# A change to a kernel

A Trainium2 kernel in raw Bass. Each change is traced through the code before it is run; then its result is given, and at the end why.

## The inputs

From the reference program:

~~~python
D_MODEL = 1024
BATCH = 1
SEQ = 2048
DEPTH = 2
CHUNK = 64
D_MIX = D_MODEL
HEAD_DIM = 64
ATT_WIDTH = D_MIX // 2
ATT_HEADS = ATT_WIDTH // HEAD_DIM
ATT_KV_HEADS = ATT_HEADS // 4
ATT_GROUP = ATT_HEADS // ATT_KV_HEADS
KV_WIDTH = ATT_KV_HEADS * HEAD_DIM
WINDOW = 128
WINDOW_CHUNKS = WINDOW // CHUNK
POOL_WIDTH = D_MIX // 4
POOL_WINDOWS = (2, 4, 8, 16)
POOL_GROUPS = len(POOL_WINDOWS)
POOL_GROUP_DIM = POOL_WIDTH // POOL_GROUPS
RET_WIDTH = D_MIX // 4
RET_HEADS = RET_WIDTH // HEAD_DIM
ROPE_BASE = 10000.0
IN_SIZES = (ATT_WIDTH, KV_WIDTH, KV_WIDTH, POOL_WIDTH, RET_WIDTH, RET_WIDTH, RET_WIDTH, RET_WIDTH)
D_IN = sum(IN_SIZES)
IN_SPLITS = [int(s) for s in np.cumsum(IN_SIZES)[:-1]]
N_EXPERTS = 32
N_EXPERT_GROUPS = 8
EXPERTS_PER_GROUP = N_EXPERTS // N_EXPERT_GROUPS
TOP_K = 2
D_EXPERT = D_MODEL // 2
EPS = 1e-6
kernel_name = "hybrid_swa_pool_retention_grouped_moe"
_drawn_inputs = setup_inputs
def setup_inputs(seed: int = 0) -> dict:
    key = jax.random.key(seed)
    ks = jax.random.split(key, 16)
    f32 = jnp.float32
    n = lambda k, shape, sc: jax.random.normal(k, shape, f32) * sc
    return {
        "x": n(ks[0], (BATCH, SEQ, D_MODEL), 1.0),
        "norm_mix": 1.0 + n(ks[1], (DEPTH, D_MODEL), 0.1),
        "w_in": n(ks[2], (DEPTH, D_MODEL, D_IN), D_MODEL ** -0.5),
        "q_norm": 1.0 + n(ks[3], (DEPTH, HEAD_DIM), 0.1),
        "k_norm": 1.0 + n(ks[4], (DEPTH, HEAD_DIM), 0.1),
        "sinks": n(ks[5], (DEPTH, ATT_HEADS), 0.5),
        "pool_w": n(ks[6], (DEPTH, POOL_GROUPS, POOL_GROUP_DIM, POOL_GROUP_DIM), POOL_GROUP_DIM ** -0.5),
        "pool_scale": 1.0 + n(ks[7], (DEPTH, POOL_WIDTH), 0.1),
        "w_out": n(ks[8], (DEPTH, D_MIX, D_MODEL), 0.5 * D_MIX ** -0.5),
        "norm_ffn": 1.0 + n(ks[9], (DEPTH, D_MODEL), 0.1),
        "router_w": n(ks[10], (D_MODEL, N_EXPERTS), D_MODEL ** -0.5),
        "router_b": n(ks[11], (N_EXPERTS,), 0.01),
        "w_gate": n(ks[12], (DEPTH, N_EXPERTS, D_MODEL, D_EXPERT), D_MODEL ** -0.5),
        "w_up": n(ks[13], (DEPTH, N_EXPERTS, D_MODEL, D_EXPERT), D_MODEL ** -0.5),
        "w_down": n(ks[14], (DEPTH, N_EXPERTS, D_EXPERT, D_MODEL), 0.5 * D_EXPERT ** -0.5),
    }
def setup_inputs(seed=0):
    import zlib
    import numpy as np
    out = dict(_drawn_inputs(seed))
    spreads = {}
    factors = {'sinks': 6.636}
    for name, (base, spread) in spreads.items():
        noise = np.random.default_rng([zlib.crc32(name.encode()), seed]).standard_normal(out[name].shape)
        drawn = base * np.exp(spread * noise) if base else spread * noise
        out[name] = __import__('jax').numpy.asarray(drawn.astype(out[name].dtype))
    for name, factor in factors.items():
        out[name] = (out[name] * factor).astype(out[name].dtype)
    return out
~~~

## The kernel

This version passes the check below. Parts that the changes do not touch are left out, as marked.

~~~python
from contextlib import ExitStack
import numpy as np
import concourse.bass as bass
from concourse import mybir
P = 128
SEQ, D, DEPTH = 2048, 1024, 2
TILES = SEQ // P
DC = D // P
DIN = 2048
HD = 64
QW, KVW, UW, RW = 512, 128, 256, 256
Q0, K0, V0 = 0, QW, QW + KVW
# ... lines 13 to 15 left out
NE, DE = 32, 512
FC = DE // P
NT = 168
WIDTHS = (P,) + (NT,) * 3 + (155,) * 3 + (150,) * 3 + (145,) + (140,) * 3 + (135,) * 3 + (130,) + (P,) * 14
# ... lines 20 to 26 left out
GMAX = max(GROUPS)
PIECE = D // 4
ROUNDS = -(-SEQ // NT)
STRIDE = ROUNDS * NT
PADS = 512
EPS = 1e-6
BIG = 1e30
FIRST = 4096
ARENA = 26440
WINDOWS = (2, 4, 8, 16)
F32 = mybir.dt.float32
I32 = mybir.dt.int32
U32 = mybir.dt.uint32
ALU = mybir.AluOpType
ACT = mybir.ActivationFunctionType
X = mybir.AxisListType.X
CONSTS = {}
# ... lines 44 to 51 left out
def constant_arrays():
    c = np.zeros((P, NCONST), np.float64)
    def put(name, a):
        at, n = CONSTS[name]
# ... lines 56 to 71 left out
    put("slot0", np.tile(STRIDE * np.arange(NE), (P, 1)))
# ... lines 73 to 84 left out
    at = (np.arange(SEQ) % P + 1)[:, None]
    scale = np.concatenate([gamma[None] ** at, gamma[None] ** -at * HD ** -0.5], 1)
# ... lines 87 to 113 left out
def program(nc, x, small, w_in, w_out, w_gate, w_up, w_down, consts_d, rot_d, pads_d, out):
    hrows = nc.dram_tensor("hrows", (SEQ + PADS, D), F32).ap()
    table = nc.dram_tensor("table", (NE * STRIDE, 2), I32).ap()
    hpieces, opieces = (t.rearrange("t (a c) -> (t a) c", a=4) for t in (hrows, out))
    ohalves = out.rearrange("t (k c) -> (t k) c", k=2)
    with ExitStack() as ctx:
        def sb(name, cols, dt=F32):
            return ctx.enter_context(nc.sbuf_tensor(name, [P, cols], dt))
        def sem(name):
            return ctx.enter_context(nc.semaphore(name))
        bank = [ctx.enter_context(nc.psum_tensor(f"bank{i}", [P, 512], F32)) for i in range(8)]
        bA, bB, bC, bD, bE, bF, bIP0, bIP1 = bank
        bIP = [bIP0, bIP1]
        cst = sb("cst", NCONST)
        def const(name, p0=0, p1=P):
            at, n = CONSTS[name]
            return cst[p0:p1, at:at + n]
        ident, before, ones, causal = (const(n) for n in ("ident", "before", "ones", "causal"))
# ... lines 132 to 142 left out
        gffn8 = par[:, 572:580]
# ... lines 144 to 146 left out
        tab = sb("tab", NE * GMAX * 2, I32)[:, :].rearrange("p (i g c) -> p i g c", i=NE, g=GMAX)
        quarter = sb("quarter", GMAX, I32)
        tab0 = sb("tab0", 2, I32)
        row0 = sb("row0", 1, I32)
        order = sb("order", 32, I32)
        chosen = sb("chosen", 1, I32)
        keyed = sb("keyed", 32)
        stat = sb("stat", 64)
# ... lines 155 to 160 left out
        def part(phase, n):
            at = used[phase]
            used[phase] = at + n
            assert used[phase] <= ARENA, used
            return arena[:, at:at + n]
        xf, xq = part("mix", D), part("mix", D)
        xr = [part("mix", D) for _ in range(2)]
        hq, hT = part("mix", D), part("mix", D).rearrange("p (d n) -> p d n", d=DC)
        proj = [part("mix", DIN) for _ in range(2)]
        h2n, h2T = part("mix", D), part("mix", D).rearrange("p (d n) -> p d n", d=DC)
        sq, qn, kn = part("mix", 640), part("mix", 512), part("mix", 256)
        rivals = sq[:, 0:256].rearrange("p (g j k) -> p g j k", g=8, j=4)
        keys, hot_keys, ranks, count = sq[:, 0:32], sq[:, 32:96], sq[:, 96:98], sq[:, 98:102]
        rk = part("mix", 512)
        rtmp = part("mix", 1024).rearrange("p (n h d) -> p n h d", n=4, h=8)
        rt = [part("mix", 512).rearrange("p (n h d) -> p n h d", n=2, h=8) for _ in range(2)]
# ... lines 177 to 193 left out
        mixT = part("mix", D).rearrange("p (d n) -> p d n", d=DC)
        es, sc, bi, losses = (part("mix", 32) for _ in range(4))
        r32, oh1, oh2, pick, slots, junk = (part("mix", 32) for _ in range(6))
# ... lines 197 to 202 stand in the diff
        xT_all = [part("moe", DC * 32 * GMAX) for _ in range(2)]
        sgm_all, hTm_all = (part("moe", FC * NT) for _ in range(2))
        rows0 = xg[0][:, 0:D]
        piece = part("moe", NE * GMAX).bitcast(I32).rearrange("p (i g) -> p i g", i=NE)
        consts_full, pad_rows = sem("consts_full"), sem("pad_rows")
        par_full, wout_full = sem("par_full"), sem("wout_full")
        win_scaled = sem("win_scaled")
        win_full = [sem(f"win_full{n}") for n in range(4)]
        win0_full = [sem(f"win0_full{q}") for q in range(4)]
        xr_full, rt_full = ([sem(f"{n}_full{b}") for b in range(2)] for n in ("xr", "rt"))
        xf_full, xq_full = sem("xf_full"), sem("xq_full")
        x_stored, h_stored, table_clear = sem("x_stored"), sem("h_stored"), sem("table_clear")
        w_full = [[sem(f"w_full{g}{b}") for b in range(2)] for g in range(3)]
# ... lines 216 to 221 stand in the diff
        proj_psum, proj_ready = sem("proj_psum"), sem("proj_ready")
        qk_ready, rope_ready, pe_qkrT = sem("qk_ready"), sem("rope_ready"), sem("pe_qkrT")
        qkT_ready, rT_ready, pe_scores = sem("qkT_ready"), sem("rT_ready"), sem("pe_scores")
        neg_max, exp_done, probs_ready = sem("neg_max"), sem("exp_done"), sem("probs_ready")
        inner_ready, pe_h2T, h2T_ready, pe_router = sem("inner_ready"), sem("pe_h2T"), sem("h2T_ready"), sem("pe_router")
        pe_ykv, kvd_read, ysq_ready, z_ready = sem("pe_ykv"), sem("kvd_read"), sem("ysq_ready"), sem("z_ready")
        exp_gate, silu_ready, yc_ready = sem("exp_gate"), sem("silu_ready"), sem("yc_ready")
        pe_pT, pT_ready, maps_ready, pe_fold, fold_ready = sem("pe_pT"), sem("pT_ready"), sem("maps_ready"), sem("pe_fold"), sem("fold_ready")
# ... lines 230 to 233 left out
        hq_full, pe_parts, h2T_half, r2_ready, sumsq_2, h2n_ready = sem("hq_full"), sem("pe_parts"), sem("h2T_half"), sem("r2_ready"), sem("sumsq_2"), sem("h2n_ready")
# ... lines 235 to 241 left out
        x_turned, xT_ready = sem("x_turned"), sem("xT_ready")
        y_turned, y_scaled = sem("y_turned"), sem("y_scaled")
# ... lines 244 to 252 left out
        def xT_at(b, w):
            return xT_all[b].rearrange("p (n w) -> p n w", n=DC)[:, :, 0:w]
# ... lines 255 to 263 left out
        def wait_alone(e, s, value):
            e.wait_ge(s, value)
            e.sem_inc(passed, 1)
# ... lines 267 to 271 left out
        def experts(run):
            for i in range(NE):
                run(i, i // 2, i % 2, WIDTHS[i])
# ... lines 275 to 278 left out
        def read_rounds(e, l):
            wait_alone(e, rounds_ready, l + 1)
            return e.value_load(rounds[0:1, 0:1], min_val=1, max_val=ROUNDS)
        def rows(t):
            return bass.ds(t * P, P)
        @block.sync
        def _(e):
# ... lines 286 to 288 left out
            with e.Fori(0, DEPTH) as l:
# ... lines 290 to 320 left out
                with e.If(l > 0):
                    load_par()
                    wait_alone(e, x_adds, h0 * 2 + 1)
                    load_pieces(0)
                    load_x(xf, xf_full, 0)
                def rest():
                    load_win(3, 0, DC, win_full[3])
                    e.dma_start(wout[:, :, :], w_out[bass.ds(l, 1)].rearrange(
                        "o (d p) c -> p (o d) c", p=P)).then_inc(wout_full, 16)
                    with e.If(l == 0):
                        wait_alone(e, x_adds, 1)
                        for k in range(PADS // P):
                            e.dma_start(hrows[SEQ + k * P:SEQ + (k + 1) * P, :], h2n).then_inc(pad_rows, 16)
                            e.dma_start(out[SEQ + k * P:SEQ + (k + 1) * P, :], h2n).then_inc(pad_rows, 16)
                    e.dma_start(table.rearrange("(p n) k -> p (n k)", p=P),
                                pads_d.rearrange("(p n) k -> p (n k)", p=P)).then_inc(table_clear, 16)
                def store_x(s, b):
                    t0 = l * TILES + s
                    wait_alone(e, x_new, t0 * 2)
                    e.dma_start(out[rows(s - 1), :], xr[1 - b]).then_inc(x_stored, 16)
                    if s < TILES - 1:
                        wait_alone(e, h2T_ready if s > 1 else hT_ready, t0 - 1 if s > 1 else t0 + 1)
                        wait_alone(e, x_stored, t0 * 16)
                        for a in range(4):
                            e.dma_start(hq[32 * a:32 * a + 32, :].rearrange("p (g c) -> p g c", g=4),
                                        out[rows(s - 1), PIECE * a:PIECE * a + PIECE].rearrange("(g s) c -> s g c", g=4)).then_inc(hq_full, 16)
# ... lines 347 to 359 stand in the diff
                        e.dma_start(rt[b].rearrange("p n h d -> p (n h d)"), rot_d[rows(s), :]).then_inc(rt_full[b], 16)
                        if has_next(s):
                            wait_alone(e, sumsq_f, t0 + 1)
# ... lines 363 to 365 left out
                        if tail:
                            wait_alone(e, x_stored, (t0 - 1) * 16)
# ... lines 368 to 372 left out
                def load_weights(i, b, n=None):
                    for g in range(2):
                        for k, w in enumerate((w_gate, w_up)):
                            src = w[bass.ds(l, 1), bass.ds(i, 1), :, :].rearrange("o u (p d) f -> p (o u d) f", d=DC)
                            e.dma_start(wexp[:, b, g, k * 2048:(k + 1) * 2048].rearrange("p (d f) -> p d f", d=4),
                                        src[:, 4 * g:4 * g + 4, :]).then_inc(w_full[g][b], 16)
                    if n is not None:
                        wait_alone(e, down_done, n + 1)
                    for k in range(2):
                        src = w_down[bass.ds(l, 1), bass.ds(i, 1), k * 256:(k + 1) * 256, :]
                        e.dma_start(wexp[:, b, 2, k * 2048:(k + 1) * 2048].rearrange("p (f c) -> p f c", f=2),
                                    src.rearrange("o u (f p) c -> p (o u f) c", p=P)).then_inc(w_full[2][b], 16)
# ... lines 385 to 396 left out
                R = read_rounds(e, l)
                with e.Fori(0, R) as r:
                    h = e.snap(halves)
                    wait_alone(e, x_adds, h * 2 + 1)
                    def expert(i, half, b, w):
                        n = h * 2 + i
                        wait_alone(e, gu_done, n * 2 + 2)
                        if i == 0:
                            first = e.value_load(order[0:1, 0:1], min_val=0, max_val=NE - 1)
                            slot = e.snap(first * STRIDE + r * w)
                            with e.If(r > 0):
                                load_table0(slot)
                        if i < NE - 1:
                            following = e.value_load(order[0:1, i + 1:i + 2], min_val=0, max_val=NE - 1)
                            load_table(i + 1, e.snap(following * STRIDE + r * WIDTHS[i + 1]), tab_full[(i + 1) % 4])
                        if i == 0:
# ... lines 413 to 419 stand in the diff
                    e.reg_add(halves, halves, NE // 2)
            wait_alone(e, x_adds, e.snap(halves) * 2 + 1)
            e.wait_ge(x_stored, DEPTH * TILES * 16)
            e.wait_ge(h_stored, DEPTH * TILES * 16)
            e.wait_ge(table_clear, DEPTH * 16)
            e.wait_ge(pad_rows, PADS // P * 32)
        @block.gpsimd
        def _(e):
            e.memset(h2n, 0.0)
            for k in range(2):
# ... lines 430 to 437 left out
            e.tensor_copy(tab[:, :, :, 0], const("spare").unsqueeze(1).to_broadcast([P, NE, GMAX]))
            e.drain()
            halves = e.alloc_register("pool_halves")
# ... lines 441 to 446 stand in the diff
                    o = 1 - b
                    if back:
# ... lines 449 to 452 left out
                    if front:
# ... lines 454 to 456 left out
                        dst = rk.rearrange("p (h k d) -> p h k d", h=8, k=2)
# ... lines 458 to 490 left out
                        for ph, total in ((slice(0, 64), sums), (slice(64, P), sums2)):
# ... lines 492 to 495 left out
                            e.tensor_tensor(dT[b][ph], total[ph, :, 16:],
                                            const("per_window", ph.start, ph.stop).unsqueeze(2).to_broadcast([64, 2, P]), ALU.mult)
                        e.drain()
                        e.tensor_tensor(dT[b], dT[b], uT[:, :, 16:], ALU.subtract).then_inc(pool_ready, 1)
# ... lines 500 to 505 stand in the diff
                            e.indirect_dma_start(
                                table, bass.IndirectOffsetOnAxis(ap=sloti[b][:, k:k + 1].bitcast(U32), axis=0),
                                pay[b][:, 2 * k:2 * k + 2], None).then_inc(slots_written, 16)
                        wait_alone(e, slots_written, (t0 - 1) * 32)
                        e.nop().then_inc(slots_free, 1)
                steps(e, step)
                R = read_rounds(e, l)
# ... lines 513 to 519 stand in the diff
                        e.tensor_tensor(piece[:, i, 0:GROUPS[i]], tab[:, i, 0:GROUPS[i], 0], quarter[:, 0:GROUPS[i]], ALU.add)
                        if i == NE - 1:
                            for k in range(2):
                                e.tensor_scalar(piece[:, i, GMAX - 2 + k:GMAX - 1 + k], tab[:, i, GMAX - 1, 0:1], 0.5, float(k), ALU.mult, ALU.add)
# ... lines 524 to 538 stand in the diff
                        if i >= 2:
                            wait_alone(e, x_turned, h * 2 + i - 1)
                        for g in range(GATHERS[i]):
                            e.indirect_dma_start(xg[b][:, g * PIECE:(g + 1) * PIECE], None, hpieces, bass.IndirectOffsetOnAxis(
                                ap=piece[:, i, g:g + 1].bitcast(U32), axis=0)).then_inc(gathered[b], 16)
                    def add(i, b, w):
                        done = turn * TURN_PARTS + sum(PARTS[:i])
                        if i == NE - 1:
                            for k in range(2):
                                wait_alone(e, y_scaled, done + k + 1)
                                e.indirect_dma_start(ohalves, bass.IndirectOffsetOnAxis(
# ... lines 550 to 555 stand in the diff
                                                 ysb[b][:, 0:D], None, compute_op=ALU.add).then_inc(added, 16)
                        else:
# ... lines 558 to 564 left out
                    def expert(i, half, b, w):
                        gather(i, b, w)
                        if i >= 2:
                            add(i - 2, b, WIDTHS[i - 2])
# ... lines 569 to 574 left out
        def _(e):
            halves = e.alloc_register("act_halves")
            e.reg_mov(halves, 0)
            turns = e.alloc_register("act_turns")
# ... lines 579 to 581 left out
            with e.Fori(0, DEPTH) as l:
# ... lines 583 to 603 left out
                def step(s, b, front, back, tail):
# ... lines 605 to 626 left out
                    if back:
                        e.wait_ge(neg_max, t0)
                        for k in range(2):
                            for g in range(4):
                                n = 4 * k + g
                                a(pr[:, k, g], (bC, bD)[k][:, g * P:(g + 1) * P], ACT.Exp, bias=stat[:, 16 + n:17 + n],
                                  scale=1.0, accum_out=stat[:, 24 + n:25 + n])
# ... lines 634 to 648 left out
                    def sumsq_new(s, o):
                        e.wait_ge(x_new, (l * TILES + s) * 2)
                        a(squares, xr[o], ACT.Square, accum_out=stat[:, 4:5]).then_inc(sumsq_2, 1)
                    def h2T_in():
                        e.wait_ge(pe_h2T, l * 2 + s - TILES + 1)
                        a(h2T[:, 4:8], bB[:, :].rearrange("p (d n) -> p d n", d=4), ACT.Copy).then_inc(h2T_half, 1)
                    if tail and not back:
# ... lines 656 to 661 stand in the diff
                            a(ysq[:, k], (bE, bF)[k][:, 256:384].rearrange("p (h e) -> p h e", h=2), ACT.Square)
                        e.drain().then_inc(ysq_ready, 1)
                    if front:
# ... lines 665 to 667 left out
                        a(rfb, bA[:, 384:512], ACT.Copy).then_inc(rfb_ready, 1)
# ... lines 669 to 678 left out
                    if front:
                        e.wait_ge(proj_psum, t0 * 4 + 4)
                        a(proj[b][:, 1536:2048], bIP1[:, :], ACT.Copy, scale=rf[b]).then_inc(proj_ready, 1)
                    if back:
                        e.wait_ge(pe_pv, t0)
                        a(mixT[:, 0:4].rearrange("p j n -> p (j n)"), bF[:, :], ACT.Copy).then_inc(attn_ready, 1)
                        if s == TILES:
                            router()
# ... lines 687 to 700 stand in the diff
                            if i >= 2:
                                e.wait_ge(x_adds, h * 2 + i)
                            for k in range(2):
                                if k == 0:
                                    e.wait_ge(down_half, turn * TURN_ROWS + sum(BY_ROWS[:i + 1]))
                                else:
                                    e.wait_ge(down_done, h * 2 + i + 3)
                                a(ysb[b][:, 512 * k:512 * k + 512], (bF, bIP0)[k][:, :], ACT.Copy,
                                  scale=weight.bitcast(F32)).then_inc(y_scaled, 1)
                            e.drain().then_inc(y_turned, 1)
# ... lines 711 to 715 left out
                    def expert(i, half, b, w):
                        n = h * 2 + i
                        sgm = at_width(sgm_all, w)
                        if i > 0:
                            y_scale(i - 1, 1 - b)
                        e.wait_ge(gu_done, n * 2 + 5)
                        a(sgm[:, 0:2], bC[:, 0:3 * w].rearrange("p (k n) -> p k n", n=w)[:, 0::2], ACT.Silu).then_inc(silu_done, 1)
                        a(sgm[:, 2], gu_at(2, 0, w), ACT.Silu).then_inc(silu_done, 1)
                        e.wait_ge(gu_done, n * 2 + 6)
                        a(sgm[:, 3], gu_at(3, 0, w), ACT.Silu).then_inc(silu_done, 1)
# ... lines 726 to 730 left out
        def _(e):
# ... lines 732 to 757 left out
            def bc(ap, shape):
                return ap.to_broadcast(shape)
# ... lines 760 to 764 left out
            with e.Fori(0, DEPTH) as l:
# ... lines 766 to 769 left out
                v.tensor_copy(base[:, :], const("slot0"))
# ... lines 771 to 776 left out
                e.wait_ge(x_adds, e.snap(halves) * 2 + 1)
                hT_of(0)
                norm_front(l, 0, 0)
                def norm_2(s, o):
                    t0 = l * TILES + s
# ... lines 782 to 787 stand in the diff
                        e.wait_ge(h_stored, (t0 - 1) * 16)
                    v.tensor_scalar(h2n, xr[o], stat[:, 5:6], None, ALU.mult).then_inc(h2n_ready, 1)
                def add_x(s, o, k):
                    e.wait_ge(pe_oproj, (l * TILES + s - 1) * 2 + k + 1)
# ... lines 792 to 794 left out
                    v.tensor_tensor(xr[o][:, cols], xr[o][:, cols], bIP[k][:, :], ALU.add).then_inc(x_new, 1)
                def step(s, b, front, back, tail):
# ... lines 797 to 831 left out
                        e.drain().then_inc(neg_max, 1)
                    if tail and s != TILES:
# ... lines 834 to 839 stand in the diff
                        e.wait_ge(exp_gate, t0)
                        v.tensor_scalar(eg, eg, 1.0, None, ALU.add)
# ... lines 842 to 844 left out
                        v.tensor_tensor(sg, eg, proj[o][:, RG0:RG0 + RW], ALU.mult).then_inc(silu_ready, 1)
# ... lines 846 to 967 left out
                def place(l, s, b, bank=bE):
# ... lines 969 to 973 left out
                    e.drain()
# ... lines 975 to 980 stand in the diff
                    v.tensor_tensor_reduce(junk, oh2, slots, 1.0, 0.0, ALU.mult, ALU.add, slotf[:, 1:2])
# ... lines 982 to 987 stand in the diff
                    v.scalar_tensor_tensor(out=r32, in0=junk, scalar=32.0, in1=const("place32"), op0=ALU.mult, op1=ALU.add)
# ... lines 989 to 991 left out
                    v.scalar_tensor_tensor(out=junk, in0=r32, scalar=ranks[:, 0:1], in1=const("place32"),
# ... lines 993 to 999 stand in the diff
                    v.tensor_copy(chosen[:, :], ranks[:, 1:2]).then_inc(chosen_ready, 1)
                v.tensor_scalar(tok[:, :], bc(const("token"), [P, 2]), 4.0, None, ALU.mult)
                e.drain()
                steps(e, step)
                v.tensor_tensor(base[:, :], base[:, :], const("slot0"), ALU.subtract)
# ... lines 1005 to 1013 left out
                for k, what in enumerate((ranks[:, 0:1], const("token"))):
# ... lines 1015 to 1020 stand in the diff
                e.drain()
                v.tensor_tensor(junk, junk, const("per_width"), ALU.mult)
# ... lines 1023 to 1028 left out
                e.drain()
                v.tensor_reduce(count[:, 1:2], junk[:, 0:ROUNDS], X, ALU.add)
# ... lines 1031 to 1037 stand in the diff
                        xT = xT_at(b, w)
                        e.wait_ge(gathered[b], (turn * LANE_GATHERS[b] + lane_gathers_to(i)) * 16)
# ... lines 1040 to 1048 left out
                    def y_turn(i, n, b, w):
# ... lines 1050 to 1053 left out
                        for k, bk in enumerate((bF, bIP0, bIP1)):
                            m = 3 if k < 2 else 2
# ... lines 1056 to 1066 stand in the diff
                        if i >= 1 and not BY_ROWS[i - 1]:
                            y_turn(i - 1, n - 1, 1 - b, WIDTHS[i - 1])
                        e.wait_ge(silu_done, n * 3 + 1)
                        v.tensor_tensor(hTm[:, 0], sgm[:, 0], gu_at(0, 1, w), ALU.mult).then_inc(hid_ready, 1)
                        e.wait_ge(silu_done, n * 3 + 2)
                        v.tensor_tensor(hTm[:, 1:3], sgm[:, 1:3], bD[:, 0:3 * w].rearrange("p (k n) -> p k n", n=w)[:, 0::2],
                                        ALU.mult).then_inc(hid_ready, 1)
                        e.wait_ge(silu_done, n * 3 + 3)
                        v.tensor_tensor(hTm[:, 3], sgm[:, 3], gu_at(3, 1, w), ALU.mult).then_inc(hid_ready, 1)
                        if i < NE - 1:
                            x_in(i + 1, n + 1, 1 - b, WIDTHS[i + 1])
# ... lines 1078 to 1081 left out
        def _(e):
            halves = e.alloc_register("pe_halves")
            e.reg_mov(halves, 0)
            turns = e.alloc_register("pe_turns")
            e.reg_mov(turns, 0)
            mm = nc.tensor.matmul
# ... lines 1088 to 1090 left out
            with e.Fori(0, DEPTH) as l:
                e.wait_ge(y_turned, e.snap(halves) * 2 + 1)
                e.wait_ge(par_full, (l + 1) * 16)
                def step(s, b, front, back, tail):
# ... lines 1095 to 1196 left out
                    if back:
                        e.wait_ge(qkT_ready, t0)
                        for g in range(2):
                            for c in range(2):
                                for a in range(2):
                                    ph = slice(64 * a, 64 * a + 64)
                                    q = qT[ph, g, c].rearrange("p j n -> p (j n)")
                                    at = (2 * g + c) * P
                                    dst = (bC, bD)[a]
# ... lines 1206 to 1225 left out
                        project(t0 - 1, b, 1, (4, DC))
                    if tail and not back:
# ... lines 1228 to 1233 stand in the diff
                    if tail and s != TILES:
                        router_parts()
# ... lines 1236 to 1272 left out
                    if back:
# ... lines 1274 to 1276 left out
                        for g in range(2):
                            for c in range(2):
                                for a in range(2):
                                    ph = slice(64 * a, 64 * a + 64)
                                    val = (v0w[o] if c == 0 else proj[o][:, V0:V0 + KVW])[:, 64 * g:64 * g + 64]
                                    dst = bF[ph, :].rearrange("p (j n) -> p j n", j=4)[:, 2 * g:2 * g + 2, 64 * c:64 * c + 64]
# ... lines 1283 to 1295 left out
                    elif s == TILES:
# ... lines 1297 to 1299 left out
                        router_fold()
                        project(t0, o, 1, (2, DC))
# ... lines 1302 to 1326 stand in the diff
                        start = d == 0 and k == 0 and f != 1
                        return mm(gu_at(f, k, w), lhs, xT[:, d, 0:w], start=start, stop=(d == DC - 1), skip_group_check=True)
                    def expert(i, half, b, w):
                        n = h * 2 + i
                        hTm = at_width(hTm_all, w)
                        e.wait_ge(xT_ready, n + 1)
                        if i == 0:
                            wait_alone(e, xT_part, turn + 1)
                        wait_alone(e, w_full[0][b], (h + half + 1) * 32)
                        for d in range(4):
                            for k in range(2):
                                for f in range(FC):
                                    hidden(b, f, k, d, w)
                        wait_alone(e, w_full[1][b], (h + half + 1) * 32)
                        for f in range(FC):
                            for k in range(2):
                                for d in range(4, DC):
                                    j = hidden(b, f, k, d, w)
                            if f >= 2:
                                j.then_inc(gu_done, 1)
                        e.wait_ge(y_turned, n + 1)
                        wait_alone(e, w_full[2][b], (h + half + 1) * 32)
                        if BY_ROWS[i]:
                            for f, k in ((0, 0), (1, 0), (0, 1), (1, 1), (2, 0), (3, 0), (2, 1), (3, 1)):
                                if k == 0 and f != 2:
                                    wait_alone(e, hid_ready, n * 3 + (1, 2, 2, 3)[f])
                                columns = wexp[:, b, 2, f * D:f * D + D].rearrange("p (d a j) -> p a d j", d=DC, a=4)
                                j = mm((bF, bIP0)[k][:, :], hTm[:, f, 0:w], columns[:, 2 * k:2 * k + 2], start=(f == 0), stop=(f == FC - 1))
                                if f == FC - 1:
                                    j.then_inc(down_done if k else down_half, 1)
                            return
                        for f in range(FC):
                            if f != 2:
                                wait_alone(e, hid_ready, n * 3 + (1, 2, 2, 3)[f])
                            for d in range(DC):
                                lhs = wexp[:, b, 2, f * D + d * P:f * D + d * P + P]
# ... lines 1363 to 1369 stand in the diff
def kernel(**inputs):
# ... lines 1371 to 1386 left out
~~~

## The check

Each version is built for the chip and then run in the instruction-level simulator with its race detector on. The run must end, and the outputs must be finite and agree with the reference within bounds. A version can fail by a data race, a semaphore race, a deadlock, NaN or inf, wrong values, a read of memory that it has not written, or a refusal by the build. The simulator fills memory that was never written with NaN and refuses most reads of bytes that still belong to an earlier tile.

## Change 1, to the kernel above

~~~diff
--- before.py
+++ after.py
@@ -197,6 +197,8 @@
         g2, g2n = part("mix", 16).rearrange("p (g k) -> p g k", g=8), part("mix", 16).rearrange("p (g k) -> p g k", g=8)
         g8 = [part("mix", 8) for _ in range(6)]
         slotf = part("mix", 2)
+        first_hot, first_pick, first_at = part("mix", 32), part("mix", 32), part("mix", 2)
+        spots = [rt[0].rearrange("p n h d -> p (n h d)")[:, P * k:P * k + P] for k in range(2)]
         sloti = [sb(f"sloti{b}", 2, I32) for b in range(2)]
         pay = [sb(f"pay{b}", 4, I32) for b in range(2)]
         xg, ysb = ([part("moe", GMAX * PIECE) for _ in range(2)] for _ in range(2))
@@ -216,6 +218,7 @@
         tab_full = [sem(f"tab_full{j}") for j in range(4)]
         slots_written, added = sem("slots_written"), sem("added")
         gathered = [sem(f"gathered{b}") for b in range(2)]
+        early_in, spots_ready, pe_numbers = sem("early_in"), sem("spots_ready"), sem("pe_numbers")
         tab0_in, rows0_in, chosen_ready, down_half = sem("tab0_in"), sem("rows0_in"), sem("chosen_ready"), sem("down_half")
         pe_rows0, xT_part = sem("pe_rows0"), sem("xT_part")
         sumsq_f, rf_ready, hT_ready = sem("sumsq_f"), sem("rf_ready"), sem("hT_ready")
@@ -347,13 +350,18 @@
                 def step(s, b, front, back, tail):
                     t0 = l * TILES + s
                     if s == TILES:
+                        wait_alone(e, slots_written, (t0 - 2) * 32)
+                        wait_alone(e, chosen_ready, l + 1)
+                        chosen0 = e.value_load(chosen[0:1, 0:1], min_val=0, max_val=NE - 1)
+                        e.dma_start(tab[:, 0, 0, :], table[bass.ds(e.snap(chosen0 * STRIDE), P), :]).then_inc(early_in, 16)
                         wait_alone(e, proj_psum, (l + 1) * TILES * 4)
-                        wait_alone(e, chosen_ready, l + 1)
-                        load_weights(e.value_load(chosen[0:1, 0:1], min_val=0, max_val=NE - 1), 0)
+                        load_weights(chosen0, 0)
                         store_x(TILES - 1, 1 - b)
                     if tail:
                         wait_alone(e, h2n_ready, t0 - 1)
-                        e.dma_start(hrows[rows(s - 2), :], h2n).then_inc(h_stored, 16)
+                        if s == TILES:
+                            wait_alone(e, rows0_in, h0 // (NE // 2) * 16 + 16)
+                        e.dma_start(hrows[rows(s - 2), :], h2n if s <= TILES else hq).then_inc(h_stored, 16)
                     if front:
                         if tail:
                             wait_alone(e, rope_ready, t0 - 1)
@@ -413,7 +421,6 @@
                             with e.If(r > 0):
                                 wait_alone(e, down_done, n + 1)
                                 load_weights(first, b)
-                            wait_alone(e, x_turned, h * 2 + 1)
                         else:
                             load_weights(e.value_load(order[0:1, i:i + 1], min_val=0, max_val=NE - 1), b, n)
                     experts(expert)
@@ -441,6 +448,11 @@
             e.reg_mov(halves, 0)
             turns = e.alloc_register("pool_turns")
             e.reg_mov(turns, 0)
+            def fetch_rows(slots0):
+                e.tensor_scalar(row0[:, :], slots0, 0.25, None, ALU.mult)
+                e.drain()
+                e.indirect_dma_start(rows0, None, hrows, bass.IndirectOffsetOnAxis(
+                    ap=row0[:, 0:1].bitcast(U32), axis=0)).then_inc(rows0_in, 16)
             with e.Fori(0, DEPTH) as l:
                 def step(s, b, front, back, tail):
                     t0 = l * TILES + s
@@ -500,6 +512,11 @@
                         e.drain()
                     if isinstance(s, int) and s == 1:
                         wait_alone(e, table_clear, (l + 1) * 16)
+                    if s == TILES:
+                        wait_alone(e, early_in, (l + 1) * 16)
+                        wait_alone(e, h_stored, (t0 - 2) * 16)
+                        wait_alone(e, sumsq_f, (l + 1) * TILES)
+                        fetch_rows(tab[:, 0, 0, 0:1])
                     if tail:
                         wait_alone(e, slots_ready, t0 - 1)
                         for k in range(2):
@@ -513,7 +530,7 @@
                 wait_alone(e, h_stored, (l + 1) * TILES * 16)
                 wait_alone(e, x_stored, (l + 1) * TILES * 16)
                 e.wait_ge(pad_rows, PADS // P * 32)
-                with e.Fori(0, R):
+                with e.Fori(0, R) as r:
                     h = e.snap(halves)
                     turn = e.snap(turns)
                     def pieces(i):
@@ -524,15 +541,11 @@
                         elif BY_ROWS[i]:
                             e.tensor_scalar(piece[:, i, GMAX - 1:GMAX], tab[:, i, GMAX - 1, 0:1], 0.25, None, ALU.mult)
                         e.drain()
-                    def gather_rows(turn):
-                        wait_alone(e, tab0_in, turn * 16 + 16)
-                        e.tensor_scalar(row0[:, :], tab0[:, 0:1], 0.25, None, ALU.mult)
-                        e.drain()
-                        e.indirect_dma_start(rows0, None, hrows, bass.IndirectOffsetOnAxis(
-                            ap=row0[:, 0:1].bitcast(U32), axis=0)).then_inc(rows0_in, 16)
                     def gather(i, b, w):
                         if i == 0:
-                            gather_rows(turn)
+                            with e.If(r > 0):
+                                wait_alone(e, tab0_in, turn * 16 + 16)
+                                fetch_rows(tab0[:, 0:1])
                             return
                         wait_alone(e, tab_full[i % 4], (turn * tables_to(NE - 4 + i % 4) + tables_to(i)) * 16)
                         pieces(i)
@@ -550,6 +563,11 @@
                                     ap=piece[:, i, GMAX - 2 + k:GMAX - 1 + k].bitcast(U32), axis=0), ysb[b][:, 512 * k:512 * k + 512], None,
                                     compute_op=ALU.add).then_inc(added, 16)
                         elif BY_ROWS[i]:
+                            if i == 0:
+                                wait_alone(e, tab0_in, turn * 16 + 16)
+                                wait_alone(e, rows0_in, turn * 16 + 16)
+                                e.tensor_scalar(row0[:, :], tab0[:, 0:1], 0.25, None, ALU.mult)
+                                e.drain()
                             wait_alone(e, y_scaled, done + 2)
                             row = row0[:, 0:1] if i == 0 else piece[:, i, GMAX - 1:GMAX]
                             e.indirect_dma_start(out, bass.IndirectOffsetOnAxis(ap=row.bitcast(U32), axis=0),
@@ -656,6 +674,8 @@
                         h2T_in()
                     if tail and s != TILES:
                         router()
+                    if tail and not back:
+                        a(hq, xr[1 - TILES % 2], ACT.Copy, scale=stat[:, 5:6]).then_inc(h2n_ready, 1)
                     if back:
                         e.wait_ge(pe_ykv, t0)
                         for k in range(2):
@@ -687,14 +707,20 @@
                         if s != TILES - 1:
                             sumsq_new(s, o)
                 steps(e, step)
+                def rows0_in_columns(turn):
+                    e.wait_ge(pe_rows0, turn + 1)
+                    for d in range(4, DC):
+                        a(xT_at(0, P)[:, d], bD[:, (d - 4) * P:(d - 3) * P], ACT.Copy, scale=gffn8[:, d:d + 1])
+                    e.drain().then_inc(xT_part, 1)
+                rows0_in_columns(e.snap(turns))
                 R = read_rounds(e, l)
-                with e.Fori(0, R):
+                e.wait_ge(h_stored, (l + 1) * TILES * 16)
+                e.wait_ge(x_stored, (l + 1) * TILES * 16)
+                with e.Fori(0, R) as r:
                     h = e.snap(halves)
                     turn = e.snap(turns)
-                    e.wait_ge(pe_rows0, turn + 1)
-                    for d in range(4, DC):
-                        a(xT_at(0, P)[:, d], bB[:, (d - 4) * P:(d - 3) * P], ACT.Copy, scale=gffn8[:, d:d + 1])
-                    e.drain().then_inc(xT_part, 1)
+                    with e.If(r > 0):
+                        rows0_in_columns(turn)
                     def y_scale(i, b):
                         if BY_ROWS[i]:
                             weight = tab0[:, 1:2] if i == 0 else tab[:, i, GMAX - 1, 1:2]
@@ -782,6 +808,8 @@
                     e.wait_ge(sumsq_2, t0)
                     rstd(stat[:, 5:6], stat[:, 4:5], D)
                     v.tensor_scalar(stat[:, 1:2], stat[:, 5:6], -1.0, None, ALU.mult).then_inc(r2_ready, 1)
+                    if s == TILES:
+                        return
                     if isinstance(s, int) and s == 1:
                         e.wait_ge(pad_rows, PADS // P * 32)
                     else:
@@ -834,6 +862,8 @@
                         h2T_in()
                         if not back:
                             norm_2(TILES, 1 - TILES % 2)
+                            e.wait_ge(pe_numbers, l + 1)
+                            spot(0)
                     if s == TILES:
                         add_x(TILES - 1, b, 1)
                     if back:
@@ -975,6 +1005,8 @@
                     e.wait_ge(pe_rank, t0 - 1)
                     v.tensor_tensor(slots, bank[:, 384:416], base[:, :], ALU.add)
                     e.drain()
+                    if s == TILES + 1:
+                        spot(1)
                     v.tensor_tensor(base[:, :], bank[:, 416:448], base[:, :], ALU.add)
                     v.tensor_tensor_reduce(junk, oh1, slots, 1.0, 0.0, ALU.mult, ALU.add, slotf[:, 0:1])
                     e.drain()
@@ -982,6 +1014,14 @@
                     e.drain().then_inc(rank_read, 1)
                     v.tensor_copy(sloti[b][:, :], slotf).then_inc(slots_ready, 1)
                     v.tensor_scalar(tok[:, :], tok[:, :], float(4 * P), None, ALU.add)
+                def spot(k):
+                    v.tensor_tensor(first_pick, first_hot, pick, ALU.mult)
+                    e.drain()
+                    v.scalar_tensor_tensor(out=r32, in0=slots, scalar=1.0, in1=first_pick, op0=ALU.add, op1=ALU.mult)
+                    e.drain()
+                    v.tensor_reduce(first_at[:, 1:2], r32, X, ALU.add)
+                    e.drain()
+                    v.tensor_scalar(spots[k], bF[:, 0:P], first_at[:, 0:1], first_at[:, 1:2], ALU.add, ALU.is_equal).then_inc(spots_ready, 1)
                 def choose():
                     v.tensor_tensor(junk, const("slot0"), base[:, :], ALU.subtract)
                     e.drain()
@@ -993,7 +1033,9 @@
                                            op0=ALU.is_equal, op1=ALU.mult)
                     v.scalar_tensor_tensor(out=keyed[:, :], in0=r32, scalar=ranks[:, 0:1], in1=const("first"),
                                            op0=ALU.is_equal, op1=ALU.mult)
-                    e.drain()
+                    v.tensor_scalar(first_hot, r32, ranks[:, 0:1], None, ALU.is_equal)
+                    e.drain()
+                    v.tensor_tensor_reduce(r32, first_hot, const("slot0"), 1.0, 0.0, ALU.mult, ALU.add, first_at[:, 0:1])
                     v.tensor_reduce(ranks[:, 1:2], junk, X, ALU.add)
                     v.tensor_tensor(keyed[:, :], keyed[:, :], const("keys"), ALU.add)
                     e.drain()
@@ -1015,6 +1057,13 @@
                     v.scalar_tensor_tensor(out=hot_keys[:, 32 * k:32 * k + 32], in0=const("place32"), scalar=ranks[:, 1:2],
                                            in1=bc(what, [P, 32]), op0=ALU.is_equal, op1=ALU.mult)
                 e.drain().then_inc(keys_ready, 1)
+                def rows0_in_columns(turn):
+                    xT0 = xT_at(0, P)
+                    e.wait_ge(pe_rows0, turn + 1)
+                    v.tensor_tensor(xT0[:, 0:4], bC[:, :].rearrange("p (d n) -> p d n", d=4),
+                                    bc(gffn8[:, 0:4].unsqueeze(2), [P, 4, P]), ALU.mult).then_inc(xT_ready, 1)
+                    e.drain().then_inc(x_turned, 1)
+                rows0_in_columns(e.snap(turns))
                 e.wait_ge(pe_order, l + 1)
                 v.tensor_copy(order[:, :], bB[:, 32:64])
                 v.tensor_scalar(junk, bB[:, 0:32], 1.0 / 32, None, ALU.mult)
@@ -1031,7 +1080,8 @@
                 e.drain()
                 v.tensor_copy(rounds[:, :], count[:, 1:2]).then_inc(rounds_ready, 1)
                 R = read_rounds(e, l)
-                with e.Fori(0, R):
+                e.wait_ge(h_stored, (l + 1) * TILES * 16)
+                with e.Fori(0, R) as r:
                     h = e.snap(halves)
                     turn = e.snap(turns)
                     def x_in(i, n, b, w):
@@ -1056,11 +1106,8 @@
                             y = ysb[b][:, 0:g * PIECE].rearrange("p (g d r) -> p d g r", g=g, d=DC)
                             v.transpose(y[:, 3 * k:3 * k + m], windows(bk, 0, m, w, w))
                         e.drain().then_inc(y_turned, 1)
-                    xT0 = xT_at(0, P)
-                    e.wait_ge(pe_rows0, turn + 1)
-                    v.tensor_tensor(xT0[:, 0:4], bA[:, :].rearrange("p (d n) -> p d n", d=4),
-                                    bc(gffn8[:, 0:4].unsqueeze(2), [P, 4, P]), ALU.mult).then_inc(xT_ready, 1)
-                    e.drain().then_inc(x_turned, 1)
+                    with e.If(r > 0):
+                        rows0_in_columns(turn)
                     def expert(i, half, b, w):
                         n = h * 2 + i
                         sgm, hTm = at_width(sgm_all, w), at_width(hTm_all, w)
@@ -1228,6 +1275,7 @@
                         e.wait_ge(x_new, (t0 - 1) * 2)
                         e.wait_ge(kvd_read, t0 - 1)
                         h2T_turn(b)
+                        mm(bF[:, 0:P], ones, causal, start=True, stop=True).then_inc(pe_numbers, 1)
                     chunk(1)
                     if first:
                         fold(1)
@@ -1302,25 +1350,34 @@
                         rank(t0)
                     elif tail:
                         if not back:
+                            rows_turn(e.snap(turns))
+                            e.wait_ge(h2n_ready, t0 - 2)
+                            add_spots(0, h2n)
                             e.wait_ge(rank_read, t0 - 1)
                             rank(t0)
+                            e.wait_ge(h2n_ready, t0 - 1)
+                            add_spots(1, hq).then_inc(pe_rows0, 1)
+                def rows_turn(turn):
+                    wait_alone(e, rows0_in, turn * 16 + 16)
+                    for d in range(DC):
+                        dst = (bC, bD)[d // 4][:, d % 4 * P:d % 4 * P + P]
+                        for a in range(4):
+                            at = a * PIECE + d * 32
+                            j = mm(dst[32 * a:32 * a + 32], rows0[:, at:at + 32], ident, start=(d % 4 == 0), stop=True,
+                                   skip_group_check=True)
+                    return j
+                def add_spots(k, rows2):
+                    e.wait_ge(spots_ready, l * 2 + k + 1)
+                    for d in range(DC):
+                        j = mm((bC, bD)[d // 4][:, d % 4 * P:d % 4 * P + P], rows2.rearrange("p (a d i) -> p d a i", a=4, d=DC)[:, d],
+                               spots[k], start=False, stop=True, skip_group_check=True)
+                    return j
                 steps(e, step)
                 e.wait_ge(keys_ready, l + 1)
                 mm(bB[:, 0:64], ones, hot_keys[:, :], start=True, stop=True).then_inc(pe_order, 1)
-                R = read_rounds(e, l)
                 e.wait_ge(x_new, (l + 1) * TILES * 2)
                 wait_alone(e, rank_read, (l + 1) * TILES + 1)
-                with e.Fori(0, R):
-                    h = e.snap(halves)
-                    turn = e.snap(turns)
-                    e.wait_ge(y_turned, h * 2 + 1)
-                    wait_alone(e, rows0_in, turn * 16 + 16)
-                    for d in range(DC):
-                        dst = (bA, bB)[d // 4][:, d % 4 * P:d % 4 * P + P]
-                        for a in range(4):
-                            at = a * PIECE + d * 32
-                            j = mm(dst[32 * a:32 * a + 32], rows0[:, at:at + 32], ident, start=True, stop=True)
-                    j.then_inc(pe_rows0, 1)
+                def turn_of(h, turn):
                     def hidden(b, f, k, d, w):
                         xT = xT_at(b, w)
                         lhs = wexp[:, b, d // 4, k * 2048 + d % 4 * 512 + f * P:k * 2048 + d % 4 * 512 + f * P + P]
@@ -1363,7 +1420,18 @@
                                 dst = (bF, bIP0, bIP1)[d // 3][:, (d % 3) * w:(d % 3) * w + w]
                                 j = mm(dst, lhs, hTm[:, f, 0:w], start=(f == 0 and d % 3 == 0), stop=(f == FC - 1), skip_group_check=True)
                         j.then_inc(down_done, 1)
-                    experts(expert)
+                    return expert
+                turn_of(e.snap(halves), e.snap(turns))(0, 0, 0, WIDTHS[0])
+                R = read_rounds(e, l)
+                with e.Fori(0, R) as r:
+                    h, turn = e.snap(halves), e.snap(turns)
+                    expert = turn_of(h, turn)
+                    with e.If(r > 0):
+                        e.wait_ge(y_turned, h * 2 + 1)
+                        rows_turn(turn).then_inc(pe_rows0, 1)
+                        expert(0, 0, 0, WIDTHS[0])
+                    for i in range(1, NE):
+                        expert(i, i // 2, i % 2, WIDTHS[i])
                     e.reg_add(halves, halves, NE // 2)
                     e.reg_add(turns, turns, 1)
 _SMALL = ["norm_mix", "norm_ffn", "q_norm", "k_norm", "sinks", "pool_w", "pool_scale", "router_w", "router_b"]
~~~

### Trace

1. The diff, hunk by hunk.
   - Hunk 1: `first_hot`, `first_pick` and `first_at` add 66 columns to "mix". `spots` are two [P,128] views of `rt[0]`.
   - Hunk 2: semaphores `early_in`, `spots_ready`, `pe_numbers`.
   - SP: at s == TILES it reads 128 table rows into `tab[:, 0, 0, :]`, loads weights, and waits `rows0_in` before storing tile 14. Tile 15 is stored from `hq`. The `x_turned` wait goes.
   - Pool: `fetch_rows` runs at s == TILES from `tab[:, 0, 0, 0:1]`. In the round loop it runs only for r > 0. `add` for i == 0 now waits `tab0_in` and `rows0_in` and rebuilds `row0`.
   - ACT: writes `hq` with `h2n_ready`, turns the bD half before the rounds, and adds waits on `h_stored` and `x_stored`.
   - DVE: `norm_2` returns early at TILES; `spot(0)`, `spot(1)`, additions in `choose`, and the bC half before the rounds.
   - PE: numbers into bF, `rows_turn` and `add_spots` into bC/bD, and expert 0 issued before `read_rounds`.

2. Early table read. For l=0, s=16, t0=16: SP waits `slots_written` at 14*32, so tiles 0..13 are placed. Could tile 14's scatter collide with the read? Pool waits `early_in` at 16 before the tail scatter. Closed. Entries of tiles 14 and 15 still hold the spare payload.

3. Early gather. Pool waits `h_stored` at 14*16, `sumsq_f` at 16, then gathers hrows into `rows0`. Tile 14's store waits `rows0_in` at `h0 // 16 * 16 + 16`, which is 16 for turn 0. Pool's three conditions come from SP step 15, SP's early DMA and ACT's front work, none behind that SP wait, so no cycle. Zero pads were written before DVE's `pad_rows` wait at s=1.

4. `rows0` is `xg[0][:, 0:D]`. If the phases start alike it lies over `xf`. The reload of `xf` itself waits only `sumsq_f`, and the fetch waits the last `sumsq_f`. The arena origins are left out; the total cannot be formed, and the growth is 264 bytes per partition.

5. Arithmetic of the late rows. Column n of bF holds n+1 if `causal` marks k ≤ n (its definition is left out). The test is n+1+slot0 == slot+1, so n is the slot within the first expert. A token that does not choose it gives 0 and never matches. `spot(0)` uses tile 14's `slots` and `pick` before tile 15's `place`; `spot(1)` follows the drain after the new slots. Both inputs are F32, and the [P,1] scalars are legal.

6. PSUM accumulation. `rows_turn` uses `start=(d % 4 == 0)` for each a, a quadrant of its own. The Trainium skill's PSUM page says a start clears the bank over the written quadrants, and an unstarted write overwrites clear columns. So d=0 clears, d=1..3 overwrite, and `add_spots` then adds over all 128 partitions. Values agree: both layouts index a*256+d*32+i.

7. Bank reuse. Expert 0's gates go into bC and bD while those hold rows0. PE waits `xT_ready` n+1 (DVE's read of bC) and `xT_part` turn+1 (after ACT's drain on bD). Closed. Order counts are in bB; PE no longer waits `rounds_ready` before expert 0, so gate bank f=3 would matter, but `gu_at` is left out. The retained `rank_read` wait is consistent with bE.

8. `h2n_ready` now has two incrementers. At s=17 PE waits 15, then 16. The 15th is DVE's for tile 14; ACT's 16th follows `router()`, whose waits are left out. DVE issues `r2_ready` for tile 15 after the tile 14 increment. No fault printed.

9. Overlays after the early start. ACT waits `h_stored` and `x_stored` before `sgm` and `ysb`; DVE waits `h_stored` before `hTm`. PE has read `hq` and `h2n` by `pe_rows0`. These close. SP's removed `x_turned` wait stood behind `read_rounds`, which still follows all `x_new` additions.

10. The removed dependency in round 0: who orders `tab0`? Before the change, Pool did `wait_alone(e, tab0_in, ...)`, then gathered, then `rows0_in`, PE, `pe_rows0`, and ACT waited `pe_rows0`. So every ACT access came after the `tab0` DMA had landed. Now rows0 of round 0 comes from `tab[:, 0, 0, 0:1]`, and that chain no longer includes `tab0_in`.

11. ACT still reads `weight = tab0[:, 1:2] if i == 0` in `y_scale(0, 0)`, called at the start of expert 1. Its waits: `if i >= 2` skips `x_adds`; then `down_half` and `down_done`. Does either imply `tab0_in`? They come from PE's expert 0, which waits `xT_ready`, `xT_part`, `w_full[..][0]`, `y_turned` and `hid_ready`. Those rest on `early_in`, `spots_ready`, weights and silu; none on `tab0_in`.

12. Other routes to that read. ACT's new waits are `rounds_ready`, `h_stored` and `x_stored`, none of them this DMA. Pool's new `tab0_in` wait is in `add(0)`, issued at expert 2, and its next waits are `rows0_in` and `y_scaled`, the latter after ACT's read. The DMA page of the Trainium skill says that only a DMA's full increment shows its data landed, and queue order is no substitute. No wait in the chain to ACT's read takes `tab_full[1]` or expert 1's `w_full`. SP's lines that issue the round 0 load are left out; no printed line there waits on `tab0_in`.

13. For r > 0, `fetch_rows(tab0[:, 0:1])` follows `tab0_in`, so the chain returns. The exposure is expert 0 of round 0 in both layers, at each simulation, whatever the timing makes of the values. In practice the DMA probably lands long before ACT reads, so values may be correct while the order is absent.

14. Weighing: banks, counts, early gather and slot arithmetic close on the printed lines. The unordered write of `tab0` by SP's DMA against ACT's read of `tab0[:, 1:2]` does not. Lesser uncertainties are the arena total and the unseen f=3 bank. The forecast is a data race on `tab0`.

Verdict before the run: it fails with a data race (chance of passing: 22 in 100).

### Result

The version was refused by the build.

~~~text
AssertionError: matmul: the stationary operand (lhsT) lowers to [[26440, 128], [256, 4], [1, 32]], which must be a [K, M] pattern with exactly one free dimension (got 3 dims including the partition dim); slice or rearrange lhsT so its free dims merge (the compiler back end: "RHS AP can only have one free dimension")
  line 1375, in _: steps(e, step)
  line 272, in steps: run(s, s % 2, s < TILES, 0 < s <= TILES, s > 1)
  line 1355, in step: add_spots(0, h2n)
  line 1372, in add_spots: j = mm((bC, bD)[d // 4][:, d % 4 * P:d % 4 * P + P], rows2.rearrange("p (a d i) -> p d a i", a=4, d=DC)[:, d],
~~~

## Trying a fix

The message refuses the stationary operand of the `mm` in `add_spots(0, h2n)`. The view `"p (a d i) -> p d a i"` taken at one d leaves four blocks, 256 apart, of 32 adjacent columns: `[256, 4], [1, 32]` beside the partition dim `[26440, 128]`. Since 256 is not 32, these free dims cannot merge, and a stationary operand may have only one. The added `rows2.rearrange(...)` line set this off; `add_spots(1, hq)` has it too. A repair must keep column a*256 + d*32 + i on output partition 32a + i. `rows_turn` already does so with four contiguous slices, one per quadrant, so the shared helper is the place. Separately, steps 10 to 12 hold: `y_scale(0, ...)` reads `tab0` without a printed wait on `tab0_in`, which the build refusal hid; ACT must wait there.

~~~diff
--- before.py
+++ after.py
@@ -724,4 +724,6 @@
                     def y_scale(i, b):
                         if BY_ROWS[i]:
+                            if i == 0:
+                                e.wait_ge(tab0_in, turn * 16 + 16)
                             weight = tab0[:, 1:2] if i == 0 else tab[:, i, GMAX - 1, 1:2]
                             if i >= 2:
@@ -1370,6 +1372,9 @@
                     e.wait_ge(spots_ready, l * 2 + k + 1)
                     for d in range(DC):
-                        j = mm((bC, bD)[d // 4][:, d % 4 * P:d % 4 * P + P], rows2.rearrange("p (a d i) -> p d a i", a=4, d=DC)[:, d],
-                               spots[k], start=False, stop=True, skip_group_check=True)
+                        dst = (bC, bD)[d // 4][:, d % 4 * P:d % 4 * P + P]
+                        for a in range(4):
+                            at = a * PIECE + d * 32
+                            j = mm(dst[32 * a:32 * a + 32], rows2[:, at:at + 32], spots[k], start=False, stop=True,
+                                   skip_group_check=True)
                     return j
                 steps(e, step)
~~~

Each stationary operand becomes one contiguous run of 32 columns, and the four outputs cover the same partitions that `rows_turn` wrote, so the sums and the last increment of `pe_rows0` stay. The `tab0_in` wait uses Pool's count and allocates nothing. The bank of gate f=3 beside the order counts in `bB` and the left-out waits around ACT's `router()` remain unproved, and the refusal may have hidden a race in either of them. Chance of passing: 62 in 100.

The patched version passed the check.

The run confirms that the split operand builds and that the whole patched version passes; it was not run on a chip. The operand edit cures the fault, giving up one 128-column matmul per chunk for four of 32. "which the build refusal hid" is unproven: no run tested the `tab0_in` wait alone, the lines that issue that load are left out, and the wait may add more order than needed.

## Why change 1 failed

The rule that decides the case is the message's own: a matmul's stationary operand must be a [K, M] pattern with exactly one free dimension. Two free dimensions with counts above 1, as here, merge only where the outer step equals the inner step times the inner count. Before the change the gather's turning matmuls took `rows0[:, at:at + 32]`, one contiguous run for each quadrant, so the rule was met without any check of layout. The build refuses the first such call, before any ordering is examined.

On a chip. The build refuses this version, so no program exists and nothing reaches a chip.

The trace in hindsight. Step 14 and the verdict went wrong: they forecast a data race on `tab0`, while the build refused the version before any run. The fault was an omission. Step 5 tested the operands of `spot` ("Both inputs are F32, and the [P,1] scalars are legal"), which nothing printed contradicts, but no step tested the operand layout of the matmul added in `add_spots`. Step 6 came closest: "both layouts index a*256+d*32+i" states the very strides that make the operand illegal, yet used them only to compare values. It was assumed that a matmul takes any strided view as lhsT. Step 12 also errs in a detail: it lists `rounds_ready` among ACT's new waits, but ACT's `R = read_rounds(e, l)` is an unchanged line of the diff. The printed code gave a hint: `rows_turn` turns each chunk with four matmuls, where `add_spots` asks for all four runs at once. The strided `columns[:, 2 * k:2 * k + 2]` in expert is the moving operand, so it is no precedent.

The second fault named in steps 10 to 12, ACT's read of `tab0` without `tab0_in`, is neither confirmed nor refuted: the refused version never ran, and the patched version carries the added wait. The patched version passed with the arena total, the gate bank of f=3 and ACT's `router()` waits as the change left them, so the check found no fault in these.

To carry over. When a change adds a matmul, write out the step and count of its lhsT slice and see that the free dimensions merge into one; a strided view that serves elsewhere as the moving operand is no precedent for the stationary one.
